# A change to a kernel

A Trainium2 kernel in Tile for eight cores. Each change is traced through the code before it is run; then its result is given, and at the end why.

## The inputs

From the reference program:

~~~python
D_MODEL = 1024
BATCH = 1
SEQ = 256
DEPTH = 2
GRID_W = 64
CTX_LEN = 256
EPS = 1e-6
GLA_HEADS = 4
GLA_DK = 64
GLA_DV = 128
GLA_GATE_RANK = 16
GLA_GATE_NORM = 16.0
GLA_CHUNK = 64
MLA_HEADS = 4
MLA_NOPE = 128
MLA_ROPE = 64
MLA_V = 128
MLA_Q_RANK = 256
MLA_KV_RANK = 128
MLA_SCALE = (MLA_NOPE + MLA_ROPE) ** -0.5
ROPE_BASE = 10000.0
Q_BLOCK = 128
GLA_QK_W = GLA_HEADS * GLA_DK
GLA_V_W = GLA_HEADS * GLA_DV
MLA_V_W = MLA_HEADS * MLA_V
D_MIX = GLA_V_W + MLA_V_W
IN_PARTS = (('gla_q', GLA_QK_W), ('gla_k', GLA_QK_W), ('gla_v', GLA_V_W),
            ('gla_gf', GLA_GATE_RANK), ('gla_gb', GLA_GATE_RANK), ('gla_r', GLA_V_W),
            ('mla_cq', MLA_Q_RANK), ('mla_ckv', MLA_KV_RANK), ('mla_kr', MLA_ROPE))
D_IN = sum(w for _, w in IN_PARTS)
ALL_PARTS = tuple(n for n, _ in IN_PARTS)
CTX_STATE_PARTS = ('gla_k', 'gla_v', 'gla_gf', 'gla_gb', 'mla_ckv', 'mla_kr')
D_FF_DENSE = 2816
N_EXPERTS = 8
TOP_K = 2
D_FF_EXPERT = 3584
N_MOE = DEPTH // 2
def setup_float32(seed: int = 0) -> dict:
    key = jax.random.key(0)
    ks = iter(jax.random.split(key, 32))
    nrm = lambda shape, scale: jax.random.normal(next(ks), shape, jnp.float32) * scale
    gain = lambda shape: 1.0 + 0.02 * jax.random.normal(next(ks), shape, jnp.float32)
    D = D_MODEL
    return {
        'x': nrm((BATCH, SEQ, D), 1.0),
        'c': nrm((BATCH, D), 1.0),
        'ctx': nrm((BATCH, CTX_LEN, D), 1.0),
        'c_ctx': nrm((D,), 1.0),
        'w_mod': nrm((DEPTH, D, 6 * D), 0.5 * D ** -0.5),
        'b_mod': nrm((DEPTH, 6 * D), 0.02),
        'ln1_g': gain((DEPTH, D)),
        'ln2_g': gain((DEPTH, D)),
        'w_in': nrm((DEPTH, D, D_IN), D ** -0.5),
        'w_gla_g2': nrm((DEPTH, 2, GLA_GATE_RANK, GLA_QK_W), GLA_GATE_RANK ** -0.5),
        'b_gla_g2': nrm((DEPTH, 2, GLA_QK_W), 0.1),
        'gla_norm_g': gain((DEPTH, GLA_DV)),
        'mla_q_norm_g': gain((DEPTH, MLA_Q_RANK)),
        'w_uq': nrm((DEPTH, MLA_Q_RANK, MLA_HEADS * (MLA_NOPE + MLA_ROPE)), MLA_Q_RANK ** -0.5),
        'mla_kv_norm_g': gain((DEPTH, MLA_KV_RANK)),
        'w_ukv': nrm((DEPTH, MLA_KV_RANK, MLA_HEADS * (MLA_NOPE + MLA_V)), MLA_KV_RANK ** -0.5),
        'w_out': nrm((DEPTH, D_MIX, D), D_MIX ** -0.5),
        'ffn_w_gate': nrm((N_DENSE, D, D_FF_DENSE), D ** -0.5),
        'ffn_w_up': nrm((N_DENSE, D, D_FF_DENSE), D ** -0.5),
        'ffn_w_down': nrm((N_DENSE, D_FF_DENSE, D), D_FF_DENSE ** -0.5),
        'router_w': nrm((N_MOE, D, N_EXPERTS), D ** -0.5),
        'exp_w_gate': nrm((N_MOE, N_EXPERTS, D, D_FF_EXPERT), D ** -0.5),
        'exp_w_up': nrm((N_MOE, N_EXPERTS, D, D_FF_EXPERT), D ** -0.5),
        'exp_w_down': nrm((N_MOE, N_EXPERTS, D_FF_EXPERT, D), D_FF_EXPERT ** -0.5),
        'final_norm_g': gain((D,)),
    }
def setup_float32(seed=0):
    import zlib
    import numpy as np
    out = dict(_drawn_inputs(seed))
    spreads = {}
    factors = {'ln1_g': 4.993,
     'ln2_g': 4.263,
     'b_gla_g2': 4.007,
     'gla_norm_g': 6.498,
     'mla_q_norm_g': 8.0,
     'mla_kv_norm_g': 8.0,
     'final_norm_g': 2.855}
    for name, (base, spread) in spreads.items():
        noise = np.random.default_rng([zlib.crc32(name.encode()), seed]).standard_normal(out[name].shape)
        drawn = base * np.exp(spread * noise) if base else spread * noise
        out[name] = jnp.asarray(drawn.astype(out[name].dtype))
    for name, factor in factors.items():
        out[name] = (out[name] * factor).astype(out[name].dtype)
    return out
def setup_inputs():
    return {k: jnp.asarray(v).astype(jnp.bfloat16) for k, v in setup_float32(0).items()}
~~~

## The kernel

This version passes the check below. Parts that the changes do not touch are left out, as marked.

~~~python
import math
import ml_dtypes
import numpy as np
import concourse.bass as bass
from concourse import mybir
BF = mybir.dt.bfloat16
F16 = mybir.dt.float16
F32 = mybir.dt.float32
FR = mybir.dt.float32r
I32 = mybir.dt.int32
A = mybir.AluOpType
ACT = mybir.ActivationFunctionType
AX = mybir.AxisListType
SH8 = ("core_a", "core_b", "hbm")
SH4 = ("core_b", "hbm")
SHA = ("core_a", "core_b")
EPS = 1e-6
SCALE = 192.0 ** -0.5
KB = 1024
E40 = 2.0 ** 57
def input_shard_spec():
    return {
# ... lines 23 to 34 left out
(C_I, C_EQ, C_EK, C_TF, C_TB, C_RF, C_RB, C_ONE, C_D, C_ROT, C_HF, C_HB, C_U, C_IO) = range(14)
N_FR = 12
N_CONST = 15
# ... lines 38 to 72 left out
def kernel(tc, ins, outs):
    nc = tc.nc
    V, S, T, GP, SP = nc.vector, nc.scalar, nc.tensor, nc.gpsimd, nc.sync
    G = [list(range(8))]
    SYNC = mybir.DependencyInfo(mybir.DependencyClass.Sync, mybir.DependencyReason.DATA)
# ... lines 78 to 80 left out
    with sp_cm as sp, ar_cm as ar, ps_cm as pp, tc.manual_schedule():
        def at(slot, shape, dt, name, off=0):
            return ar.tile(shape, dt, name=name, offset=slot * 8 * KB + off)
        def bank(dt=F32):
            return pp.tile([128, 512 if dt in (F32, FR) else 1024], dt, name="bank", tag="bank")
        def mm(out, lhsT, rhs, start, stop):
            return T.matmul(out, lhsT=lhsT, rhs=rhs, start=start, stop=stop)
        gate = [None]
        def dma(eng, out, in_):
            i = eng.dma_start(out=out, in_=in_)
            if gate[0] is not None:
                tc.add_manual_dep(i.ins, gate[0].ins.name, SYNC, reason="keep the DMA queue free for exchanges")
            return i
# ... lines 94 to 100 left out
        tmr = sp.tile([128, 2, 1024], BF, name="tmr")
        tmc = sp.tile([128, 2, 8], F32, name="tmc")
        rc7 = [sp.tile([128, 8, 2, 32], F16, name=f"rc7_{i}") for i in range(4)]
        outall = sp.tile([128, 2, 2, 512], BF, name="outall")
        crow = sp.tile([16, 128], BF, name="crow")
# ... lines 106 to 116 left out
        identb = sp.tile([128, 128], BF, name="identb")
        GP.memset(identb[:], 1.0)
        GP.affine_select(out=identb[:], in_=identb[:], pattern=[[-1, 128]], compare_op=A.is_equal, fill=0.0,
                         base=0, channel_multiplier=1)
        w0 = at(5, [128, 8, 512], FR, "w0")
        GP.memset(w0[:, :, 448:512].bitcast(F32), 0.0)
        wg2b = sp.tile([128, 2, 128], BF, name="wg2b")
        GP.memset(wg2b[:], 0.0)
        vr1 = sp.tile([128, 128], BF, name="vr1")
        vr2 = sp.tile([18, 128], BF, name="vr2")
# ... lines 127 to 129 left out
        cod = sp.tile([128, 512], FR, name="cod")
        V.memset(cod[:].bitcast(F32), 1.0)
        epsc = sp.tile([128, 1], F32, name="epsc")
        V.memset(epsc[:], EPS)
        junkw = sp.tile([128, 512], BF, name="junkw")
        V.memset(junkw[:], 0.0)
        def warm(n, w=512, ps=None):
            ps = bank() if ps is None else ps
            for i in range(n * 512 // w):
                mm(ps[:, 0:w], junkw[:, 0:128], junkw[:, 0:w], i == 0, i == n * 512 // w - 1)
            return ps
        psc = bank(BF)
        T.transpose(psc[:, 0:16], crow[:], identb[0:16, 0:16])
        cT = sp.tile([128, 16], F32, name="cT")
        V.tensor_copy(cT[:], psc[:, 0:16])
        csg = sp.tile([128, 16], F32, name="csg")
# ... lines 146 to 150 left out
        c4 = sp.tile([128, 8, 4], F16, name="c4")
# ... lines 152 to 154 left out
        def mod_mm(psv, w, t0, t1):
            for t in range(t0, t1):
                for k in range(8):
                    mm(psv[:, t, :], w[:, k, t * 128:(t + 1) * 128], c4[:, k, :], k == 0, k == 7)
        def mod_sum(psv, ntile, o):
            sb = sp.tile([128, ntile, 2], F32, name=f"ms{ntile}")
            V.tensor_copy(sb[:], psv[:, :, 2:4])
            return V.tensor_tensor(o, psv[:, :, 0:2], sb[:], A.add)
        allrecv = [rc0[:], rcm[0][:], rcm[1][:], h2all[:], hall[:], tmr[:], tmc[:], outall[:]] + \
            [t[:] for t in rc1[0] + rc1[1] + rc3 + rc7]
        with tc.collective(replica_groups=G, shared_outs=allrecv, sems=31) as cc:
            semi = iter(cc.sems)
            def send(dst, src, **kw):
                s = next(semi)
                n = cc.remote_dma_broadcast_einops(dst, src, remote_sem=s, **kw)
                return dst, s, n
            def recv(h):
                dst, s, n = h
                cc.wait_inc(s, n, acquire=[dst])
            ss = sp.tile([128, 4], F32, name="ss")
            rs = sp.tile([128, 4], F32, name="rs")
            rsh = sp.tile([128, 4], F16, name="rsh")
            rsl = sp.tile([128, 4], F32, name="rsl")
            dg = actf[:].rearrange("p a c -> p (a c)")[:, 0:1024].rearrange("p (t h c) -> p t h c", t=4, h=2)
            def squares(c):
                a_, b_ = 2 * c, 2 * c + 1
                junk = at(19, [128, 1024], BF, f"junk{a_}")
                S.activation(junk[:], xt[:, a_, :], ACT.Square, accum_out=ss[:, a_:a_ + 1])
                junk = at(19, [128, 1024], BF, f"junk{b_}", off=2048)
                return V.scalar_tensor_tensor(junk[:], xt[:, b_, :], 1.0, xt[:, b_, :], A.mult, A.mult,
                                              accum_out=ss[:, b_:b_ + 1])
            def rstds(c):
                s2 = slice(2 * c, 2 * c + 2)
                S.activation(rs[:, s2], ss[:, s2], ACT.Ln, scale=1.0 / 1024, bias=epsc[:])
                S.activation(rs[:, s2], rs[:, s2], ACT.Exp, scale=-0.5)
                V.tensor_copy(rsh[:, s2], rs[:, s2])
                V.tensor_tensor(rsl[:, s2], rs[:, s2], rsh[:, s2], A.subtract)
# ... lines 192 to 196 left out
            m0 = sp.tile([128, 2, 2], F32, name="m0")
# ... lines 198 to 210 left out
            def load_win(l, dst, sel):
                v = ins["w_in"][l].rearrange("(k p) c -> p k c", p=128)
                for i in sel:
                    dma(SP, dst[:, :, dst_[i]:dst_[i] + wid[i]], v[:, :, bass.ds(offs[i], wid[i])])
# ... lines 215 to 225 left out
            cbt = sp.tile([128, N_CONST * 128], BF, name="cbt")
# ... lines 227 to 233 left out
            cs = sp.tile([128, 512], F32, name="cs")
# ... lines 235 to 247 left out
            def load_ffn():
                dma(SP, wfg, ins["ffn_w_gate"][0].rearrange("(k p) c -> p k c", p=128))
                dma(SP, wfu, ins["ffn_w_up"][0].rearrange("(k p) c -> p k c", p=128))
                dma(SP, wfd[:, 0:2, :], ins["ffn_w_down"][0, 0:256].rearrange("(k p) c -> p k c", p=128))
                dma(SP, wfd[0:96, 2, :], ins["ffn_w_down"][0, 256:352])
# ... lines 253 to 256 left out
            for e in range(2):
                for i in range(3):
                    for kind, v in (("g", gv[e]), ("u", uv[e])):
                        for h in range(2):
                            ks = slice(4 * h, 4 * h + 4)
                            pieces.append((e * 7 + i * 2 + (kind == "u"), 0, kind, e, i, [128, 8, 512],
                                           v[:, ks, i * 512:(i + 1) * 512], ks))
                pieces.append((e * 7 + 6, 0, "g", e, 3, [128, 8, 256], gv[e][:, :, 1536:1792], slice(0, 8)))
                pieces.append((e * 7 + 6, 4 * KB, "u", e, 3, [128, 8, 256], uv[e][:, :, 1536:1792], slice(0, 8)))
            for i in range(4):
                for e in range(2):
                    for h in range(2):
                        ks = slice(7 * h, 7 * h + 7)
                        pieces.append((14 + 2 * i + e, 0, "d", e, i, [128, 14, 256],
                                       dv[e][:, ks, i * 256:(i + 1) * 256], ks))
            etile = {}
            done = [0]
            def load_pieces(cnt, g=None):
                gate[0] = g
                for n, off, kind, e, i, shape, src, sl in pieces[done[0]:done[0] + cnt]:
                    if (kind, e, i) not in etile:
                        etile[kind, e, i] = at(slots[n], shape, BF, f"e{kind}{e}{i}", off=off)
                    dma(SP, etile[kind, e, i][:, sl, :], src)
                done[0] += cnt
# ... lines 281 to 288 left out
            vT1 = sp.tile([128, 128], F32, name="vT1")
            vT2 = sp.tile([128, 16], F32, name="vT2")
# ... lines 291 to 293 left out
            b1[0] = sp.tile([128, 8, 2], F32, name="b1_0")
            a1[0] = sp.tile([128, 8, 2], F32, name="a1_0")
# ... lines 296 to 298 left out
            tmpa = sp.tile([128, 8, 2], F32, name="tmpa")
# ... lines 300 to 305 left out
            cst = sp.tile([128, N_FR * 128], FR, name="cst")
            cb = lambda i, n=1: cst[:, i * 128:(i + n) * 128]
            cbf = lambda i, n=1: cbt[:, i * 128:(i + n) * 128]
            wg2r = sp.tile([128, 2, 128], FR, name="wg2r")
            GP.tensor_copy(w0[:, :, 384:448], wi0[:, :, 384:448])
            GP.tensor_copy(w0[:, :, 0:128], wi0[:, :, 0:128])
            GP.tensor_copy(wg2r[:], wg2b[:])
            GP.tensor_copy(cst[:], cbt[:, 0:N_FR * 128])
            GP.tensor_copy(w0[:, :, 128:256], wi0[:, :, 128:256])
            wkvr = sp.tile([128, 2, 256], FR, name="wkvr")
            wuqr = sp.tile([128, 2, 2, 128], FR, name="wuqr")
            wr2 = sp.tile([128, 2, 2, 128], FR, name="wr2")
            GP.tensor_copy(w0[:, :, 256:384], wi0[:, :, 256:384])
            def fold_kv(eng, l):
                eng.tensor_scalar(wkvr[:, l, :], wukvb[:, l, :], vT2[:, 14 + l:15 + l], None, A.mult)
            def fold_q(eng, l):
                for k in range(2):
                    g = vT2[:, 10 + 2 * l + k:11 + 2 * l + k]
                    eng.tensor_scalar(wuqr[:, l, k, :], wuqb[:, l, k, 0:128], g, None, A.mult)
                    eng.tensor_scalar(wr2[:, l, k, 0:64], wuqb[:, l, k, 128:192], g, None, A.mult)
                    src = wuqb[:, l, k, 128:192].rearrange("p (h a d) -> p h a d", h=2, a=2)
                    dst = wr2[:, l, k, 64:128].rearrange("p (h a d) -> p h a d", h=2, a=2)
                    eng.tensor_scalar(dst[:, :, 0, :], src[:, :, 1, :], g, -1.0, A.mult, A.mult)
                    eng.tensor_scalar(dst[:, :, 1, :], src[:, :, 0, :], g, None, A.mult)
            wi1 = at(15, [128, 8, 512], BF, "wi1")
            rtb = sp.tile([128, 8, 8], BF, name="rtb")
            h0 = at(3, [128, 8, 512], FR, "h0")
            def norm0():
                psv2 = bank(BF)
                for c in range(2):
                    for f0 in range(0, 8, 2):
                        ps = bank()
                        for f in (f0, f0 + 1):
                            for t in range(2):
                                o = ps[:, (f - f0) * 256 + t * 128:(f - f0) * 256 + (t + 1) * 128]
                                xs = xt[:, 2 * c + t, f * 128:(f + 1) * 128]
                                mm(o, xs, dg[:, 2 * c + t, 0, :], True, False)
                                mm(o, xs, dg[:, 2 * c + t, 1, :], False, True)
                        for f in (f0, f0 + 1):
                            src = ps[:, (f - f0) * 256:(f - f0 + 1) * 256]
                            dst = h0[:, f, c * 256:(c + 1) * 256]
                            if (f // 2) % 2 == 0:
                                V.tensor_scalar(dst, src, a1[0][:, f, c:c + 1], b1[0][:, f, c:c + 1], A.mult, A.add)
                            else:
                                S.activation(dst, src, ACT.Identity, scale=a1[0][:, f, c:c + 1], bias=b1[0][:, f, c:c + 1])
                T.transpose(psv2[:, 0:16], vr2[0:16, :], identb[0:16, 0:16])
                V.tensor_copy(vT2[:], psv2[:, 0:16])
            ones = cb(C_ONE)
            onesb = cbf(C_ONE)
            identh = sp.tile([128, 128], F16, name="identh")
            V.tensor_copy(identh[:], identb[:])
            c80 = sp.tile([128, 1], F32, name="c80")
            V.memset(c80[:], 80.0)
            lsc = sp.tile([128, 1], F32, name="lsc")
            V.memset(lsc[:], math.log(SCALE))
            mixs = [sp.tile([128, 8, 64], F16, name="mix0"), sp.tile([128, 8, 32], F16, name="mix1")]
            mr = [sp.tile([128, 4, 2], F32, name="mr0"), sp.tile([128, 6, 2], F32, name="mr1")]
            mrs = sp.tile([128, 6, 2], F32, name="mrs")
            SC = 16
            def scr(i, nm, dt=F32, w=512):
                return ar.tile([128, w], dt, name=nm, offset=int(SC * 8 * KB + i * 2 * KB))
            def proj(ps, w, c, h, n, mid=None):
                for a_ in range(0, n, 256):
                    for k in range(8):
                        mm(ps[:, a_:a_ + 256], w[:, k, c:c + 128], h(k, a_, a_ + 256), k == 0, k == 7)
                    if mid is not None and a_ == 0:
                        mid()
            def mods(i):
                t0, n = (0, 4) if i == 0 else (4, 6)
                psv = bank()[:, 0:4 * n].rearrange("p (t c) -> p t c", c=4)
                for t in range(n):
                    for k in range(8):
                        mm(psv[:, t, :], wmr[:, k, (t0 + t) * 128:(t0 + t + 1) * 128], c4[:, k, :], k == 0, k == 7)
                def total():
                    V.tensor_copy(mrs[:, 0:n, :], psv[:, :, 2:4])
                    V.tensor_tensor(mr[i][:], psv[:, :, 0:2], mrs[:, 0:n, :], A.add)
                return total
            def send_mods(i):
                return send(rcm[i][:], mr[i][:], repeat="R p t c -> S p R t c")
            def gla(l, h, w, nq):
                L = f"g{l}"
                nb = nq // 128
                v4 = lambda t: t[:].rearrange("p (b d) -> p b d", d=128)
                n4 = lambda t: t[:, 0:nq].rearrange("p (b d) -> p b d", d=128)
                gF = scr(3, L + "gF", FR)
                gB = scr(4, L + "gB", FR)
                SS = scr(10, L + "SS", FR)
                ss3 = SS[:].rearrange("p (c d) -> p c d", d=128)
                ss3f = SS[:].bitcast(F32).rearrange("p (c d) -> p c d", d=128)
                seqf = [2, 3, 0, 1]
                seqb = [3, 2, 1, 0]
                V.memset(gF[:].bitcast(F32), 0.0)
                V.memset(gB[:].bitcast(F32), 0.0)
                def half(ps, c, a_):
                    for k in range(8):
                        mm(ps[:, a_:a_ + 256], w[:, k, c:c + 128], h(k, a_, a_ + 256), k == 0, k == 7)
# ... lines 402 to 404 left out
                half(psA, 384, 256)
                S.copy(cod[0:32, :], psA[0:32, :])
                half(psB, 0, 256)
                qk = scr(5, L + "qk", FR)
# ... lines 409 to 412 left out
                lse = scr(1, L + "lse")
                S.activation(lse[:], psP[:], ACT.Abs)
                S.activation(lse[:], lse[:], ACT.Exp, scale=-1.0)
                S.activation(lse[:], lse[:], ACT.Ln, bias=1.0)
                mn = scr(2, L + "mn")
                V.tensor_scalar(mn[:], psP[:], 0.0, None, A.min)
                V.tensor_tensor(v4(gF)[:, :, 0:64], v4(mn)[:, :, 0:64], v4(lse)[:, :, 0:64], A.subtract)
                V.tensor_tensor(v4(gB)[:, :, 64:128], v4(mn)[:, :, 64:128], v4(lse)[:, :, 64:128], A.subtract)
                psVt, psD, psq, psk2 = bank(), bank(), bank(), bank()
                half(psVt, 128, 0)
                mm(psq[:, 0:nq], cb(C_EQ), qk[:, 0:nq], True, True)
                mm(psk2[:, 0:nq], cb(C_EK), qk[:, 0:nq], True, True)
                half(psVt, 128, 256)
                vt = scr(12, L + "vt", FR)
                S.copy(vt[:], psVt[:])
                half(psD, 256, nq - 256)
                psX = bank()
                for b in range(nb):
                    c = slice(b * 128, (b + 1) * 128)
                    mm(psX[:, c], v4(gF)[:, b, :], cb(C_HF), True, False)
                    mm(psX[:, c], v4(gB)[:, b, :], cb(C_HB), False, True)
                ps3, psk, psV, ps2 = bank(), bank(), bank(), bank()
                mm(v4(ps3)[:, :, 0:64], cb(C_RF), v4(gF)[:, :, 0:64], True, True)
                mm(v4(ps3)[:, :, 64:128], cb(C_RB), v4(gB)[:, :, 64:128], True, True)
                for b in range(4):
                    mm(psk[:, b * 128:(b + 1) * 128], qk[:, b * 128:(b + 1) * 128], cb(C_EK), True, True)
                for b in range(4):
                    mm(psV[:, b * 128:(b + 1) * 128], vt[:, b * 128:(b + 1) * 128], cb(C_I), True, True)
                eq = scr(1, L + "eq")
                ek = scr(0, L + "ek")
                S.activation(eq[:, 0:nq], psX[:, 0:nq], ACT.Exp, scale=1.0 / 16)
                S.activation(ek[:, 0:nq], psX[:, 0:nq], ACT.Exp, scale=-1.0 / 16)
                e3 = scr(7, L + "e3")
                S.activation(e3[:], ps3[:], ACT.Exp, scale=1.0 / 16)
                vv = scr(9, L + "vv", FR)
                S.copy(vv[:], psV[:])
                qt = scr(14, L + "qt", FR)
                kt = scr(13, L + "kt", FR)
                V.scalar_tensor_tensor(qt[:, 0:nq], eq[:, 0:nq], E40, psq[:, 0:nq], A.min, A.mult)
                V.scalar_tensor_tensor(kt[:, 0:nq], ek[:, 0:nq], E40, psk2[:, 0:nq], A.min, A.mult)
                kh = scr(8, L + "kh", FR)
                V.tensor_tensor(kh[:], psk[:], e3[:], A.mult)
                for b in range(nb):
                    c = slice(b * 128, (b + 1) * 128)
                    mm(ps2[:, c], v4(gF)[:, b, :], cb(C_TF), True, False)
                    mm(ps2[:, c], v4(gB)[:, b, :], cb(C_TB), False, True)
                if nq == 256:
                    mm(ps2[:, 510:512], v4(gF)[:, 3, :], cb(C_TF)[:, 126:128], True, True)
                    mm(ps2[:, 256:258], v4(gB)[:, 2, :], cb(C_TB)[:, 0:2], True, True)
                e2 = scr(6, L + "e2")
                S.activation(e2[:, 0:nq], ps2[:, 0:nq], ACT.Exp, scale=1.0 / 16)
                if nq == 256:
                    S.activation(e2[64:128, 256:258], ps2[64:128, 256:258], ACT.Exp, scale=1.0 / 16)
                    S.activation(e2[0:64, 510:512], ps2[0:64, 510:512], ACT.Exp, scale=1.0 / 16)
                bd = scr(11, L + "bd", F32, w=8)
                for i in range(2):
                    f, b = seqf[i + 1] * 128 + 127, seqb[i + 1] * 128
                    GP.tensor_copy(bd[0:64, i:i + 1], e2[0:64, f:f + 1])
                    GP.tensor_copy(bd[64:128, i:i + 1], e2[64:128, b:b + 1])
                pf, pb = bank(), bank()
                for c in range(nq // 256 - 1, -1, -1):
                    for p_, z in ((pf, slice(0, 64)), (pb, slice(64, 128))):
                        for b in (2 * c, 2 * c + 1):
                            x = slice(b * 128, (b + 1) * 128)
                            mm(p_[:, x], kt[z, x], qt[z, x], True, True)
                kv = bank()
                for i in range(3):
                    for z, sq_ in ((slice(0, 64), seqf), (slice(64, 128), seqb)):
                        mm(kv[z, i * 128:(i + 1) * 128], v4(kh)[:, sq_[i], z], v4(vv)[:, sq_[i], :], True, True)
                lr = scr(12, L + "lr")
                S.copy(ss3[:, 1, :], kv[:, 0:128])
                if nq > 256:
                    half(psD, 256, 0)
                S.activation(lr[:, 0:nq], psD[:, 0:nq], ACT.Relu, bias=c80[:])
                S.activation(lr[:, 0:nq], lr[:, 0:nq], ACT.Exp, scale=-1.0, bias=c80[:])
                S.activation(lr[:, 0:nq], lr[:, 0:nq], ACT.Ln, bias=1.0)
                S.activation(lr[:, 0:nq], lr[:, 0:nq], ACT.Exp, scale=-1.0)
                am_ = [scr(7, L + "amf", FR), scr(3, L + "amb", FR)]
                qh = scr(4, L + "qh", FR)
                qhb = scr(15, L + "qhb", FR)
                def states():
                    GP.memset(qhb[0:64, 0:nq].bitcast(F32), 0.0)
                    if nq > 256:
                        V.tensor_tensor(qh[:, 0:nq], psq[:, 0:nq], e2[:, 0:nq], A.mult)
                        GP.tensor_copy(qhb[64:128, 0:nq], qh[64:128, 0:nq])
                        GP.memset(qh[64:128, 0:nq].bitcast(F32), 0.0)
                    else:
                        GP.memset(qh[64:128, 0:nq].bitcast(F32), 0.0)
                        V.tensor_tensor(qh[0:64, 0:nq], psq[0:64, 0:nq], e2[0:64, 0:nq], A.mult)
                        V.tensor_tensor(qhb[64:128, 0:nq], psq[64:128, 0:nq], e2[64:128, 0:nq], A.mult)
                    V.scalar_tensor_tensor(ss3[:, 2, :], ss3f[:, 1, :], bd[:, 0:1], kv[:, 128:256], A.mult, A.add)
                    V.scalar_tensor_tensor(ss3[:, 3, :], ss3f[:, 2, :], bd[:, 1:2], kv[:, 256:384], A.mult, A.add)
                def masked(c):
                    for t, p, i in ((am_[0], pf, C_TF), (am_[1], pb, C_TB)):
                        x = slice(c * 256, (c + 1) * 256)
                        V.tensor_tensor(t[:, x].rearrange("p (b d) -> p b d", d=128), p[:, x].rearrange(
                            "p (b d) -> p b d", d=128), cbf(i).unsqueeze(1).to_broadcast([128, 2, 128]), A.mult)
                rg = scr(14, L + "rg")
                sq = scr(5, L + "sq", FR)
                ln_ = scr(2, L + "ln")
                po = {}
                def outs_(c):
                    po[c] = bank()
                    for b in (2 * c, 2 * c + 1):
                        x = slice(b * 128, (b + 1) * 128)
                        o = po[c][:, (b % 2) * 128:(b % 2 + 1) * 128]
                        i, j = seqf.index(b), seqb.index(b)
                        if i:
                            mm(o, ss3[:, i, :], qh[:, x], True, False)
                        if j:
                            mm(o, ss3[:, j, :], qhb[:, x], not i, False)
                        mm(o, v4(vv)[:, b, :], am_[0][:, x], False, False)
                        mm(o, v4(vv)[:, b, :], am_[1][:, x], False, True)
                    S.activation(sq[:, c * 256:(c + 1) * 256], po[c][:, 0:256], ACT.Square)
                def norms(c):
                    x = slice(c * 256, (c + 1) * 256)
                    V.tensor_tensor(rg[:, x], po[c][:, 0:256], rg[:, x], A.mult)
                    psR = bank()
                    mm(psR[:, 0:256], ones, sq[:, x], True, True)
                    S.activation(ln_[:, x], psR[:, 0:256], ACT.Ln, scale=1.0 / 128, bias=epsc[:])
                    S.activation(ln_[:, x], ln_[:, x], ACT.Exp, scale=-0.5)
                def mixed(c):
                    x = slice(c * 256, (c + 1) * 256)
                    t3 = lambda t: t[:, x].rearrange("p (s i) -> p s i", i=32)
                    V.tensor_tensor(mixs[l][:].rearrange("p s (c i) -> p c s i", i=32)[:, c], t3(rg), t3(ln_), A.mult)
                gate_out = lambda: V.scalar_tensor_tensor(rg[:, 0:nq], psD[:, 0:nq], vT2[:, 8 + l:9 + l], lr[:, 0:nq],
                                                          A.mult, A.mult)
                if nq > 256:
                    masked(1)
                    states()
                    outs_(1)
                    masked(0)
                    warm(3, ps=ps3)
                else:
                    warm(4, ps=ps3)
                    masked(0)
# ... lines 549 to 555 left out
                if nq > 256:
# ... lines 557 to 559 left out
                    total()
                else:
                    warm(4, ps=ps3)
                mixed(0)
            def mla(l, h, w, nq):
                L = f"m{l}"
                nblk = nq // 128
                if l == 0:
                    fold_kv(V, 0)
                    fold_q(V, 0)
                    fold_kv(GP, 1)
                    fold_q(GP, 1)
                psA, psB, psC0, psS = bank(), bank(), bank(), bank()
                half = lambda ps, c, a_: [mm(ps[:, a_:a_ + 256], w[:, k, c:c + 128], h(k, a_, a_ + 256), k == 0, k == 7)
# ... lines 574 to 579 left out
                half(psB, 384, 256)
                mm(psS[:], ones, sqk[:], True, True)
                rk = scr(1, L + "rk")
                S.activation(rk[:], psS[:], ACT.Ln, scale=1.0 / 128, bias=epsc[:])
# ... lines 584 to 592 left out
                psK, psKn = bank(), bank()
                mm(psK[:], cb(C_ROT), krs[:], True, True)
                latent = lambda: V.tensor_tensor(ckn[:], psA[:], rk[:], A.mult)
                if nq > 256:
# ... lines 597 to 602 left out
                up = lambda: mm(psKn[:], wkvr[:, l, 0:128], ckn[:], True, True)
                for i, p_ in enumerate(psC1):
                    for k in range(8):
                        mm(p_[:, 0:256], w[:, k, 256:384], h(k, i * 256, i * 256 + 256), k == 0, k == 7)
                    if i == 0:
                        up()
                Kn = scr(6, L + "Kn", FR)
                S.copy(Kn[:], psKn[:])
                kx = scr(4, L + "kx", FR)
                V.tensor_tensor(kx[:], psK[:], cs[:], A.mult)
                for i, p_ in enumerate(psC1):
                    V.tensor_copy(cq1[:, i * 256:i * 256 + 256], p_[:, 0:256])
                mm(psK2[:], cb(C_D), kx[:], True, True)
                K2 = scr(5, L + "K2", FR)
                S.copy(K2[:], psK2[:])
                cq, sqq = [cq0, cq1], [sq0, sq1]
                psQn, psQr = bank(), bank()
# ... lines 620 to 626 left out
                for a_ in range(0, nq, 256):
                    S.copy(Qn[:, a_:a_ + 256], psQn[:, a_:a_ + 256])
                S.activation(sq1[:, 0:nq], cq1[:, 0:nq], ACT.Square)
                sc, mxs, Ps = {}, {}, {}
                k0 = lambda b: 0 if b < 2 else 256
                def score(b):
                    q = slice(b * 128, (b + 1) * 128)
                    p = bank()
                    n = 512 - k0(b)
                    mm(p[:, 0:n], Qn[:, q], Kn[:, k0(b):512], True, False)
                    mm(p[:, 0:n], Q2[:, q], K2[:, k0(b):512], False, True)
                    sc[b] = p
                score(0)
                psq = bank()
                for b in range(nblk):
                    for j in range(2):
                        mm(psq[:, 2 * b:2 * b + 2], sqq[j][:, b * 128:(b + 1) * 128], onesb[:, 0:2], j == 0, j == 1)
                rq = scr(12, L + "rq", F32, w=8)
                S.activation(rq[:, 0:2 * nblk], psq[:, 0:2 * nblk], ACT.Ln, scale=1.0 / 256, bias=epsc[:])
                S.activation(rq[:, 0:2 * nblk], rq[:, 0:2 * nblk], ACT.Exp, scale=-0.5, bias=lsc[:])
                def rowmax(b):
                    n = 512 - k0(b)
                    mx = sp.tile([128, 4], F32, name=L + f"mx{b}", tag=f"mx{b}")
                    V.reduce_max(mx[:, 0:1], sc[b][:, 0:n], axis=AX.X)
                    V.tensor_scalar(mx[:, 1:2], mx[:, 0:1], rq[:, 2 * b:2 * b + 1], -1.0, A.mult, A.mult)
                    P = scr([15, 15.5, 0, 0.5][b], L + f"P{b}", F16)
                    S.activation(P[:, 0:n], sc[b][:, 0:n], ACT.Exp, scale=rq[:, 2 * b:2 * b + 1], bias=mx[:, 1:2],
                                 accum_out=mx[:, 2:3])
                    mxs[b], Ps[b] = mx, P
                def norm(b):
                    n = 512 - k0(b)
                    mx, P = mxs[b], Ps[b]
                    V.reciprocal(mx[:, 3:4], mx[:, 2:3])
                    dn = scr([3, 3.25, 3.5, 3.75][b], L + f"dn{b}", F16, w=128)
                    V.tensor_scalar(dn[:], identh[:], mx[:, 3:4], None, A.mult)
                    dns[b] = dn
                dns = {}
                pT = {}
                def trans(b):
                    psT = bank()
                    nkb = (512 - k0(b)) // 128
                    for j in range(nkb):
                        mm(psT[:, j * 128:(j + 1) * 128], Ps[b][:, j * 128:(j + 1) * 128], dns[b][:], True, True)
                    PT = scr([2, 2.5, 1, 1.5][b], L + f"PT{b}", F16)
                    (S.copy if b in (0, 3) else V.tensor_copy)(PT[:, 0:nkb * 128], psT[:, 0:nkb * 128])
                    pT[b] = PT
                psO = {}
                mv = mixs[l][:].rearrange("p s (c i) -> p c s i", i=32)
                def pv(b):
                    c = b // 2
                    if c not in psO:
                        psO[c] = warm(2) if c == 0 else bank()
                    q = slice((b % 2) * 128, (b % 2) * 128 + 128)
                    nkb = (512 - k0(b)) // 128
                    for j in range(nkb):
                        vb = k0(b) // 128 + j
                        mm(psO[c][:, q], Vt[:, vb * 128:(vb + 1) * 128], pT[b][:, j * 128:(j + 1) * 128], j == 0, j == nkb - 1)
                    if b % 2:
                        (S.copy if c else V.tensor_copy)(mv[:, c], psO[c][:, 0:256].rearrange("p (s i) -> p s i", i=32))
                Vt = scr(7, L + "Vt", F16)
                psVv = bank()
# ... lines 688 to 691 left out
                rowmax(0)
                S.copy(Vt[:], psVv[:])
                warm(3, ps=psq)
                rowmax(1)
                norm(0)
# ... lines 697 to 716 left out
            def mixing(l, h, w, nq):
                with tc.If(pid < 4) as cmp:
                    gla(l, h, w, nq)
                with cmp.Else():
                    mla(l, h, w, nq)
            x4 = lambda t: t.rearrange("p f (c i) -> p f c i", i=32)
            def bch(ap, fs, c):
                return ap[:, fs, 0:c].unsqueeze(3).to_broadcast([128, fs.stop - fs.start, c, 32])
            HALF = [slice(0, 4), slice(4, 8)]
            QUART = [slice(2 * i, 2 * i + 2) for i in range(4)]
            def gated_add(x, pss, g, nt, nm):
                c = nt // 32
                t = sp.tile([128, 8, nt], F32, name=nm + "t", tag="nxa")
                sq = sp.tile([128, 8, nt], BF, name=nm + "sq", tag="nsq")
                def add(fs):
                    V.tensor_tensor(x[:, fs, :], x[:, fs, :], t[:, fs, :], A.add)
                    S.activation(sq[:, fs, :], x[:, fs, :], ACT.Square)
                for i, fs in enumerate(QUART):
                    V.tensor_tensor(x4(t[:, fs, :]), x4(pss[i]), bch(g, fs, c), A.mult)
                    if i:
                        add(QUART[i - 1])
                add(QUART[3])
                return sq
            def gated_norm(x, pss, g, nt, nm):
                sq = gated_add(x, pss, g, nt, nm)
                ps = bank()
                for f in range(8):
                    mm(ps[:, 0:nt], onesb, sq[:, f, :], f == 0, f == 7)
                r = sp.tile([128, nt], F32, name=nm + "rstd", tag="nrstd")
                S.activation(r[:], ps[:, 0:nt], ACT.Ln, scale=1.0 / 1024, bias=epsc[:])
                S.activation(r[:], r[:], ACT.Exp, scale=-0.5)
                return r
            def modulate(out, x, r, nt, a, b, nm, after=None):
                c = nt // 32
                xa = sp.tile([128, 8, nt], F32, name=nm + "xa", tag="nxa")
                for i, fs in enumerate(HALF):
                    V.tensor_tensor(x4(xa[:, fs, :]), x4(x[:, fs, :]), bch(a, fs, c), A.mult)
                last = None
                for i, fs in enumerate(QUART):
                    V.tensor_tensor(xa[:, fs, :], xa[:, fs, :], r[:].unsqueeze(1).to_broadcast([128, 2, nt]), A.mult)
                    last = V.tensor_tensor(x4(out[:, fs, :]), x4(xa[:, fs, :]), bch(b, fs, c), A.add)
                    if after:
                        after(i, fs)
                return last
            norm0()
            load_ffn()
            mixing(0, lambda k, a, b: h0[:, k, a:b], w0, 512)
            def out_proj(l, nt, after=None):
                hs_ = []
                last = None
                mx = mixs[l][:].rearrange("p s t -> p (s t)")
                n = 8 * nt
                for p in range(4):
                    pt = scr(4 + p, f"op{l}_{p}", F16, w=2 * n)
                    for f2 in range(2):
                        f = 2 * p + f2
                        pd = bank()
                        mm(pd[:, 0:n], wout[l][:, f * 128:(f + 1) * 128], mx, True, True)
                        last = (S.copy if f2 == 0 else V.tensor_copy)(pt[:, f2 * n:(f2 + 1) * n], pd[:, 0:n])
                    hs_.append(send(rc1[l][p][:], pt[:].rearrange("p (f s c) -> p f s c", f=2, s=8),
                                    rearrange="R p f S c -> S p R f c"))
                if after:
                    after(last)
                return hs_
            def gather_sum(hs_, rc, nt, sel=range(4)):
                px = []
                for p in sel:
                    ps = bank()
                    px.append(ps[:, 0:2 * nt].rearrange("p (f t) -> p f t", t=nt))
                    recv(hs_[p])
                    for r_ in range(8):
                        mm(px[-1], identh[:], rc[p][:, r_, :, :], r_ == 0, r_ == 7)
                return px
            GP.memset(wi1[:, :, 448:512], 0.0)
            he = [send_mods(0)]
            hop = out_proj(0, 64, lambda last: load_pieces(2, last))
            xres = sp.tile([128, 8, 64], F32, name="xres0")
            psx = bank(BF)
            for f in range(8):
                T.transpose(psx[:, f * 64:(f + 1) * 64], xo[:, f * 128:(f + 1) * 128], identb[0:64, 0:64])
            S.copy(xres[:].rearrange("p f t -> p (f t)"), psx[:, 0:512])
            recv(he[0])
            mod = {}
            mtile = sp.tile([128, 80, 2], F32, name="mtile")
# ... lines 801 to 806 left out
            def gain(l, p, gcol, nm):
                o = sp.tile([128, 8, 2], F32, name=nm)
                V.scalar_tensor_tensor(o[:], mod[l, p], 1.0, bc2(vT1[:, gcol:gcol + 8], 8), A.add, A.mult)
                return o
# ... lines 811 to 815 left out
            h2 = sp.tile([128, 8, 64], F16, name="h2s0", tag="hsend")
# ... lines 817 to 819 left out
            def send_h2(i, fs):
                hs_.append(send(h2all[:, i], h2[:, fs, :], repeat="R p f c -> S p R f c"))
            warm(11)
            last = modulate(h2, x1, r, 64, a2[0], mod[0, 3], "n2_0", send_h2)
            d = mtile[:, 32:80, :]
            recv(he[1])
# ... lines 826 to 835 left out
            g2 = [mod[0, 5], mod[1, 5]]
            gate[0] = last
            load_win(1, wi1, [0, 1, 2, 3, 4])
            dma(SP, wout[1][:], ins["w_out"][1])
            dma(SP, rtb[:], ins["router_w"][0].rearrange("(k p) e -> p k e", p=128))
            load_pieces(7, last)
            MT = [128, 128, 96]
            h2k = lambda k: h2all[:, k // 2, :, k % 2, :]
# ... lines 844 to 849 left out
            for ft in range(3):
                m = MT[ft]
                pg, pu = (pg0, pu0) if ft == 0 else (bank(), bank())
                if ft:
                    for ps, w in ((pg, wfg), (pu, wfu)):
                        for k in range(8):
                            mm(ps[0:m, :], w[:, k, ft * 128:ft * 128 + m], h2k(k), k == 0, k == 7)
                sg = scr(ft, f"sg{ft}")
                S.activation(sg[0:m, :], pg[0:m, :], ACT.Silu)
                V.tensor_tensor(actf[0:m, ft, :], pu[0:m, :], sg[0:m, :], A.mult)
            S.preload_act_table_set("natural_log_exp_and_others")
            hp = []
            lastc = None
            for p in range(4):
                pt = scr(4 + p, f"part{p}", F16, w=1024)
                for f2 in range(2):
                    f = 2 * p + f2
                    pd = bank()
                    for ft in range(3):
                        m = MT[ft]
                        mm(pd[:], wfd[0:m, ft, f * 128:(f + 1) * 128], actf[0:m, ft, :], ft == 0, ft == 2)
                    lastc = (S.copy if f2 == 0 else V.tensor_copy)(pt[:, f2 * 512:(f2 + 1) * 512], pd[:])
                hp.append(send(rc3[p][:], pt[:].rearrange("p (f s c) -> p f s c", f=2, s=8),
                               rearrange="R p f S c -> S p R f c"))
                if p == 3:
                    load_pieces(2, lastc)
            px = gather_sum(hp, rc3, 64)
            x2 = x1
            r = gated_norm(x2, px, g2[0], 64, "r1")
            h1 = sp.tile([128, 8, 64], F16, name="h1s", tag="hsend")
            hs_ = []
            def send_h1(i, fs):
                hs_.append(send(hall[:, i], h1[:, fs, :], repeat="R p f c -> S p R f c"))
            warm(17)
            last = modulate(h1, x2, r, 64, a1[1], b1[1], "n1_1", send_h1)
            load_pieces(11, last)
            def hx(k, a, b):
                c, r0_, r1_ = a // 256, (a % 256) // 32, (a % 256) // 32 + (b - a) // 32
                return hall[:, k // 2, r0_:r1_, k % 2, c * 32:(c + 1) * 32]
            for h in hs_:
                recv(h)
            mixing(1, hx, wi1, 256)
            def after_op1(last):
                load_pieces(3, last)
            hop = out_proj(1, 32, after_op1)
            warm(4)
# ... lines 896 to 899 left out
            xa = sp.tile([128, 8, 32], F32, name="xa2", tag="nxa")
            hb = sp.tile([128, 8, 32], BF, name="hb")
            hh = sp.tile([128, 8, 32], F16, name="hh")
            V.tensor_tensor(x4(xa[:]), x4(x3), bch(a2[1], slice(0, 8), 1), A.mult)
            for fs in HALF:
                V.tensor_tensor(xa[:, fs, :], xa[:, fs, :], r[:].unsqueeze(1).to_broadcast([128, 4, 32]), A.mult)
                V.tensor_tensor(x4(hh[:, fs, :]), x4(xa[:, fs, :]), bch(b2[1], fs, 1), A.add)
                GP.tensor_tensor(x4(hb[:, fs, :]), x4(xa[:, fs, :]), bch(b2[1], fs, 1), A.add)
            psl = bank()[0:32, 0:8]
            for f in range(8):
                mm(psl, hh[:, f, :], rtb[:, f, :], f == 0, f == 7)
            m8 = sp.tile([32, 8], F32, name="m8")
            ee = sp.tile([32, 8], F32, name="ee")
            den = sp.tile([32, 1], F32, name="den")
            cmb = sp.tile([32, 8], F32, name="cmb")
# ... lines 915 to 922 left out
            for h in range(2):
                pst = bank(BF)
                for f in range(4):
                    T.transpose(pst[0:32, f * 128:(f + 1) * 128], hb[:, 4 * h + f, :], identb[:])
                tml = (V.tensor_copy if h else S.copy)(tm[:, h * 512:(h + 1) * 512], pst[0:32, 0:512])
            htm = send(tmr[:], tm[:], repeat="R (j q) c -> S (R q) j c", sizes={"j": 2})
            S.preload_act_table_set("silu_and_others")
# ... lines 930 to 934 left out
            MS = 16
            def msc(off, shape, dt, nm):
                return ar.tile(shape, dt, name=nm, offset=MS * 8 * KB + off)
            ex = pid // 2 * 2
            msk = sp.tile([128, 2, 2], BF, name="msk")
            mskf = sp.tile([128, 2, 2], F32, name="mskf")
            V.tensor_scalar(msk[:], tmc[:, :, bass.ds(ex, 2)], 0.0, None, A.is_gt)
            V.tensor_copy(mskf[:], msk[:])
            psp = eb[7]
            mm(psp[:, 4:6], onesb, msk[:, 0, :], True, False)
            mm(psp[:, 4:6], onesb, msk[:, 1, :], False, True)
            mm(psp[:, 0:2], cbf(C_U), msk[:, 0, :], True, True)
            mm(psp[:, 2:4], cbf(C_U), msk[:, 1, :], True, False)
            mm(psp[:, 2:4], onesb, msk[:, 0, :], False, True)
            cnt = sp.tile([128, 4], I32, name="cnt")
            V.tensor_scalar(cnt[:, 0:2], psp[:, 4:6], 16.0, None, A.max)
            big = sp.tile([128, 2], F32, name="big")
# ... lines 952 to 955 left out
            pos = sp.tile([128, 2, 2], F32, name="pos")
# ... lines 957 to 960 left out
            def select(dst, e, val):
                for j in range(2):
                    V.tensor_scalar(dst[e][:, j, :], iota, pos[:, j, e:e + 1], val[:, j, e:e + 1], A.is_equal, A.mult)
# ... lines 964 to 979 left out
            def dmm(r, out, lhsT, rhs, start, stop):
                return T.matmul(out.shape_from_register(srs[r]), lhsT=lhsT, rhs=rhs.shape_from_register(srs[r]),
                                start=start, stop=stop)
            recv(htm)
            hs = [msc((4 + 4 * e) * KB, [128, 8, 256], BF, f"hs{e}") for e in range(2)]
            def gather(e):
                for f in range(0, 8, 2):
                    ps = eb[4 * e + f // 2]
                    for f2 in range(2):
                        for j in range(2):
                            dmm(e, ps[:, f2 * 256:(f2 + 1) * 256], tmr[:, j, (f + f2) * 128:(f + f2 + 1) * 128],
                                sel[e][:, j, :], j == 0, j == 1)
                    o, i = hs[e][:, f:f + 2, :], ps[:].rearrange("p (f c) -> p f c", f=2)
                    if f % 4:
                        r = csr[mybir.EngineType.Activation][e]
                        S.activation(o.shape_from_register(r), i.shape_from_register(r), ACT.Copy)
                    else:
                        r = csr[mybir.EngineType.DVE][e]
                        V.tensor_copy(o.shape_from_register(r), i.shape_from_register(r))
# ... lines 999 to 1002 left out
            cw = sp.tile([128, 2, 2], F32, name="cw")
            def weights():
                V.tensor_copy(cw[:], tmc[:, :, bass.ds(ex, 2)])
                select(selw, 0, cw)
            am = [msc((12 + 7 * e) * KB, [128, 14, 256], BF, f"am{e}") for e in range(2)]
            nb_ = 0
            for e in range(2):
                for a_ in range(7):
# ... lines 1011 to 1026 left out
                    if q == 1 or a_ == 6:
                        load_pieces(min(4 if q else 2, 44 - done[0]))
            S.preload_act_table_set("natural_log_exp_and_others")
            swt = [msc((30 + e) * KB, [128, 2, 256], BF, f"swt{e}") for e in range(2)]
# ... lines 1031 to 1039 left out
            DB = [eb[4], eb[5], eb[0], eb[3]]
            cps = [S.copy, V.tensor_copy]
            def down(u):
                f, e = u // 2, u % 2
                py = DB[u % 4]
                for k in range(14):
                    dmm(e, py[:, 0:256], etile["d", e, f // 2][:, k, f % 2 * 128:(f % 2 + 1) * 128], am[e][:, k, :],
                        k == 0, k == 13)
                yst[u] = msc(4 * KB + u % 4 * 512, [128, 256], BF, f"yst{u}")
                cps[u % 2](yst[u][:], py[:, 0:256])
            def turn(u):
                e = u % 2
                pt = eb[6 + u % 2]
                mm(pt[:, 0:128], yst[u][:, 0:128], identb[:], True, True)
                dmm(2, pt[:, 128:256], yst[u][:, 128:256], identb[:], True, True)
                ysl[u] = msc(6 * KB + u % 4 * 512, [128, 256], BF, f"ysl{u}")
                cps[1 - u % 2](ysl[u][:], pt[:, 0:256])
# ... lines 1057 to 1078 left out
            t4 = sp.tile([128, 8, 32], F32, name="t4", tag="nxa")
            sq = sp.tile([128, 8, 32], BF, name="sq4", tag="nsq")
            xb = sp.tile([128, 8, 32], BF, name="xb")
            psf = bank()
            psts = [bank(BF), bank(BF)]
            def turn_out(f):
                T.transpose(psts[f // 4][0:32, f % 4 * 128:(f % 4 + 1) * 128], xb[:, f, :], identb[:])
# ... lines 1086 to 1099 left out
            rf = sp.tile([32, 1], F32, name="rf")
# ... lines 1101 to 1116 left out
~~~

## The check

Each version is built for the chip and then run in the instruction-level simulator with its race detector on. The run must end, and the outputs must be finite and agree with the reference within bounds. A version can fail by a data race, a semaphore race, a deadlock, NaN or inf, wrong values, a read of memory that it has not written, or a refusal by the build. The simulator fills memory that was never written with NaN and refuses most reads of bytes that still belong to an earlier tile. Tile gives a tile its slot at its first write; tiles of one tag take their slots in the order in which the code first writes them, while other ready work may be reordered; a deadlock over slots is found when the kernel is built.

## Change 1, to the kernel above

~~~diff
--- before.py
+++ after.py
@@ -425,6 +425,9 @@
                 half(psVt, 128, 256)
                 vt = scr(12, L + "vt", FR)
                 S.copy(vt[:], psVt[:])
+                if nq == 256:
+                    qc = sp.tile([128, 256], F32, name="qc", tag="nxa")
+                    S.copy(qc[64:128, :], psq[64:128, 0:256])
                 half(psD, 256, nq - 256)
                 psX = bank()
                 for b in range(nb):
@@ -452,13 +455,27 @@
                 V.scalar_tensor_tensor(kt[:, 0:nq], ek[:, 0:nq], E40, psk2[:, 0:nq], A.min, A.mult)
                 kh = scr(8, L + "kh", FR)
                 V.tensor_tensor(kh[:], psk[:], e3[:], A.mult)
-                for b in range(nb):
-                    c = slice(b * 128, (b + 1) * 128)
-                    mm(ps2[:, c], v4(gF)[:, b, :], cb(C_TF), True, False)
-                    mm(ps2[:, c], v4(gB)[:, b, :], cb(C_TB), False, True)
-                if nq == 256:
-                    mm(ps2[:, 510:512], v4(gF)[:, 3, :], cb(C_TF)[:, 126:128], True, True)
-                    mm(ps2[:, 256:258], v4(gB)[:, 2, :], cb(C_TB)[:, 0:2], True, True)
+                def start_sums():
+                    for b in range(nb):
+                        c = slice(b * 128, (b + 1) * 128)
+                        mm(ps2[:, c], v4(gF)[:, b, :], cb(C_TF), True, False)
+                        mm(ps2[:, c], v4(gB)[:, b, :], cb(C_TB), False, True)
+                    if nq == 256:
+                        mm(ps2[:, 510:512], v4(gF)[:, 3, :], cb(C_TF)[:, 126:128], True, True)
+                        mm(ps2[:, 256:258], v4(gB)[:, 2, :], cb(C_TB)[:, 0:2], True, True)
+                pf, pb = bank(), bank()
+                def pairs():
+                    for c in range(nq // 256 - 1, -1, -1):
+                        for p_, z in ((pf, slice(0, 64)), (pb, slice(64, 128))):
+                            for b in (2 * c, 2 * c + 1):
+                                x = slice(b * 128, (b + 1) * 128)
+                                mm(p_[:, x], kt[z, x], qt[z, x], True, True)
+                if nq > 256:
+                    start_sums()
+                    pairs()
+                else:
+                    pairs()
+                    start_sums()
                 e2 = scr(6, L + "e2")
                 S.activation(e2[:, 0:nq], ps2[:, 0:nq], ACT.Exp, scale=1.0 / 16)
                 if nq == 256:
@@ -469,12 +486,6 @@
                     f, b = seqf[i + 1] * 128 + 127, seqb[i + 1] * 128
                     GP.tensor_copy(bd[0:64, i:i + 1], e2[0:64, f:f + 1])
                     GP.tensor_copy(bd[64:128, i:i + 1], e2[64:128, b:b + 1])
-                pf, pb = bank(), bank()
-                for c in range(nq // 256 - 1, -1, -1):
-                    for p_, z in ((pf, slice(0, 64)), (pb, slice(64, 128))):
-                        for b in (2 * c, 2 * c + 1):
-                            x = slice(b * 128, (b + 1) * 128)
-                            mm(p_[:, x], kt[z, x], qt[z, x], True, True)
                 kv = bank()
                 for i in range(3):
                     for z, sq_ in ((slice(0, 64), seqf), (slice(64, 128), seqb)):
@@ -499,7 +510,7 @@
                     else:
                         GP.memset(qh[64:128, 0:nq].bitcast(F32), 0.0)
                         V.tensor_tensor(qh[0:64, 0:nq], psq[0:64, 0:nq], e2[0:64, 0:nq], A.mult)
-                        V.tensor_tensor(qhb[64:128, 0:nq], psq[64:128, 0:nq], e2[64:128, 0:nq], A.mult)
+                        GP.tensor_tensor(qhb[64:128, 0:nq], qc[64:128, 0:nq], e2[64:128, 0:nq], A.mult)
                     V.scalar_tensor_tensor(ss3[:, 2, :], ss3f[:, 1, :], bd[:, 0:1], kv[:, 128:256], A.mult, A.add)
                     V.scalar_tensor_tensor(ss3[:, 3, :], ss3f[:, 2, :], bd[:, 1:2], kv[:, 256:384], A.mult, A.add)
                 def masked(c):
@@ -508,7 +519,7 @@
                         V.tensor_tensor(t[:, x].rearrange("p (b d) -> p b d", d=128), p[:, x].rearrange(
                             "p (b d) -> p b d", d=128), cbf(i).unsqueeze(1).to_broadcast([128, 2, 128]), A.mult)
                 rg = scr(14, L + "rg")
-                sq = scr(5, L + "sq", FR)
+                sq = scr(5, L + "sq", BF)
                 ln_ = scr(2, L + "ln")
                 po = {}
                 def outs_(c):
@@ -528,7 +539,7 @@
                     x = slice(c * 256, (c + 1) * 256)
                     V.tensor_tensor(rg[:, x], po[c][:, 0:256], rg[:, x], A.mult)
                     psR = bank()
-                    mm(psR[:, 0:256], ones, sq[:, x], True, True)
+                    mm(psR[:, 0:256], onesb, sq[:, x], True, True)
                     S.activation(ln_[:, x], psR[:, 0:256], ACT.Ln, scale=1.0 / 128, bias=epsc[:])
                     S.activation(ln_[:, x], ln_[:, x], ACT.Exp, scale=-0.5)
                 def mixed(c):
@@ -772,7 +783,7 @@
                         f = 2 * p + f2
                         pd = bank()
                         mm(pd[:, 0:n], wout[l][:, f * 128:(f + 1) * 128], mx, True, True)
-                        last = (S.copy if f2 == 0 else V.tensor_copy)(pt[:, f2 * n:(f2 + 1) * n], pd[:, 0:n])
+                        last = (S.copy if f2 else V.tensor_copy)(pt[:, f2 * n:(f2 + 1) * n], pd[:, 0:n])
                     hs_.append(send(rc1[l][p][:], pt[:].rearrange("p (f s c) -> p f s c", f=2, s=8),
                                     rearrange="R p f S c -> S p R f c"))
                 if after:
@@ -868,7 +879,7 @@
                     for ft in range(3):
                         m = MT[ft]
                         mm(pd[:], wfd[0:m, ft, f * 128:(f + 1) * 128], actf[0:m, ft, :], ft == 0, ft == 2)
-                    lastc = (S.copy if f2 == 0 else V.tensor_copy)(pt[:, f2 * 512:(f2 + 1) * 512], pd[:])
+                    lastc = (S.copy if f2 else V.tensor_copy)(pt[:, f2 * 512:(f2 + 1) * 512], pd[:])
                 hp.append(send(rc3[p][:], pt[:].rearrange("p (f s c) -> p f s c", f=2, s=8),
                                rearrange="R p f S c -> S p R f c"))
                 if p == 3:
~~~

### Trace

1. Hunks in order.
 - Hunk 1: for nq == 256, a new `qc` `[128, 256]` F32 in `sp`, tag `nxa`; ScalarE copies `psq[64:128, 0:256]` into its partitions 64 to 127.
 - Hunk 2: the `ps2` matmuls go into `start_sums()` and the `pf`/`pb` matmuls into `pairs()`, both ahead of `e2`. For nq 512 the sums come first, for nq 256 the pairs do.
 - Hunk 3: the old place of `pf`, `pb` is deleted.
 - Hunk 4: in `states()`, nq 256, `qhb[64:128]` is written by `GP.tensor_tensor` from `qc` and `e2` in place of VectorE from `psq`.
 - Hunks 5 and 6: `sq` in arena position 5 becomes BF, and its reduction takes `onesb`.
 - Hunks 7 and 8: the copy engines of `out_proj` and of the FFN down loop swap, so `last` and `lastc` become ScalarE instructions.

2. `qc`, bytes written against bytes read. The write covers partitions 64..127, columns 0..255. The only read is `qc[64:128, 0:nq]` under nq == 256, the same bytes. Partitions 0..63 are never written and never read. Both lines stand under nq == 256: the copy by its own `if`, the read in the `else` of `if nq > 256`, and nq is only 512 or 256. No unwritten byte is reached.

3. Source of `qc`. `mm(psq[:, 0:nq], cb(C_EQ), qk[:, 0:nq], True, True)` fills all 128 rows of columns 0..255 before the copy in the code, and the copy depends on it. Later readers of `psq` are the `qt` instruction and the `qh[0:64]` product on VectorE. Could ScalarE and VectorE read that bank at once, a collision by the Trainium skill's PSUM page? The two are accesses to one bank of one tile, which Tile serializes for two engines; besides, `qt` waits for `eq`, which ScalarE issues after the `qc` copy, and the skill describes ScalarE as strict FIFO. Tile's dependency is the line that orders them.

4. Tag `nxa`. Its other tiles include `t` of `gated_add` (`[128, 8, 64]` F32, 2048 bytes), `xa` of `modulate`, `xa2` and `t4`. `qc` needs 1024 bytes, so the slot does not grow. First writes around it: `n1_1xa` in `modulate(h1, ...)`, then `qc` inside `mixing(1, ...)`, then the `t` of the next `gated_add`. Does anything still use `n1_1xa` after `qc`? Its last reader is the final `V.tensor_tensor(x4(out...))` of that modulate, traced before `mixing(1)`. Does `qc` hold up what follows? Its last reader is the GP product in `states()`, which needs `qc` and `e2`, both inside `gla`. So even with one slot the chain runs forward with no cycle. The number of slots is in unprinted lines, and the argument does not need it.

5. The branch: `qc` lives only under `tc.If(pid < 4)`. The Else branch has `sp` tiles too (`mx{b}`), but no access to `qc`. Later `nxa` users are traced after the If, a discrete scheduling unit, and wait on its release.

6. `GP.tensor_tensor` legality. Operands: `qhb` (arena 15, FR), `qc` (`sp`), `e2` (arena 6, F32). None is PSUM, which GpSimd cannot touch; this is what the copy is for. All three start at partition 64, shape `[64, 256]`. The output keeps dtype FR for the matmul `mm(o, ss3[:, j, :], qhb[:, x], ...)`. `e2[:, 0:nq]` is written over 256 columns first. The value is the same fp32 product.

7. GpSimd neighbours. Before it: memset of `qhb[0:64]` and of `qh[64:128]`. The page on GPSIMD warns that consecutive Pool instructions are no barrier between cores. The product reads `qc` and `e2`, written by ScalarE, and writes `qhb[64:128]`, which the memset does not touch. No core reads another's output. The PE read of `qhb` waits for both writers through Tile.

8. PSUM slots with the new order, taking eight banks. First writes by the printed lines: `psVt`, `psq`, `psk2`, `psD`, `psX`, `ps3`, `psk`, `psV` make eight. Before the next one is written, `vt` frees `psVt`. Long-lived are `psD` (to `gate_out`), `psq` (to `states`) and `ps3` (to `warm(..., ps=ps3)`).

9. nq 256: now `pf`, `pb`, then `ps2`, then `kv`. Free for them: `psVt` (after `vt`), `psX` (after `ek`), `psk2` (after `kt`), `psk` (after `kh`), `psV` (after `vv`), five banks for four tiles. Each release is a ScalarE or VectorE instruction traced ahead of `pairs()` and fed only by earlier matmuls. Does any wait on `ps2`? `qt`, `kt` and `kh` take `eq`, `ek`, `e3`, from `psX` and `ps3`; none does. Live after `kv`: `psD`, `psq`, `ps3`, `pf`, `pb`, `ps2`, `kv`, seven, and `e2` frees `ps2` before the first `po[c]`. No slot cycle.

10. nq 512: TensorE order is `ps2`, `pf`, `pb`, `kv` as before; the lines formerly between were ScalarE and GP ones. `pf` and `pb` need not count on the release of `ps2`: the five banks of step 9 suffice.

11. Operands of moved matmuls. `pairs()` reads `kt` and `qt`, written just above. For nq 256, c = 0 only, b = 0 and 1, columns 0..255, all written. For nq 512, c = 1 then 0 covers 512. `start_sums()` reads `gF` and `gB` (arena 3 and 4) before `amb` and `qh` are written there. Row tile 0..63 writes `pf` and 64..127 writes `pb`, separate banks, so the row-tile hazard of the PSUM page does not arise. Inside `ps2` each start/stop group ends before the next opens, so the clearing of bits hurts nobody.

12. `sq` in BF. Arena position 5 is 2048 bytes; the tile takes 1024. `po[c]` columns 0..255 go to `sq` columns of chunk c, and the matmul reads the same columns. `onesb = cbf(C_ONE)` is BF in `cbt`, so both operands are bf16 and accumulation stays fp32 in PSUM. Does rounding matter? Each positive square errs by at most about 2^-9, hence the mean too, and the rsqrt by half, about 0.1 %. There is no `accum_out`. The bf16 exponent range equals that of fp32. Small against outputs that come from bf16 work.

13. Swapped copies. `f2 == 0` goes to VectorE, `f2 == 1` to ScalarE; the two halves of `pt` are disjoint, and each `send` follows both copies. `last` and `lastc` are still the trip f = 7. The gate only adds a Sync edge from a DMA to a ScalarE instruction fed by earlier matmuls. Slot releases of DMA targets are tracked apart from it. No cycle.

14. Weighing. Omitted lines (402–404, 409–412, 549–555) hide the first banks and the nq 256 call of `states()`; nothing printed conflicts. The riskiest new access is the GP product on `qc`, closed by `S.copy(qc[64:128, :], psq[64:128, 0:256])`; next is the bank order in step 9, closed by the earlier `vt`, `ek`, `kt`, `kh`, `vv` reads. The forecast is that the version passes.

Verdict before the run: it passes the check (chance of passing: 88 in 100).

### Result

The version passed the check.

## Why change 1 passed

A near version deadlocked:

~~~text
concourse.bass_interp.DeadlockException: Deadlock detected!
Tile g1qt_1562 (needed by I-1564, InstTensorScalarPtr from kernel.py::454) is waiting for a slot of tag 'offset=159744 bytes=2048 bufs=1 align_bytes=32' of pool 'arena' (bufs=1); live tiles on the bytes of that tag's free slots: g1qc_1525.
If tiles on the same bytes must be live at the same time, give one of them other bytes, for example with offset= or a larger ring window.
Core 0, ins I-1565, InstTensorScalarPtr from kernel.py::455 deadlocked waiting for instruction I-1564, InstTensorScalarPtr from kernel.py::454 to start in instruction I-1565
[cut]
~~~

From that version to this one:

~~~diff
--- before.py
+++ after.py
@@ -427,5 +427,5 @@
                 S.copy(vt[:], psVt[:])
                 if nq == 256:
-                    qc = scr(14.5, L + "qc", F32, w=256)
+                    qc = sp.tile([128, 256], F32, name="qc", tag="nxa")
                     S.copy(qc[64:128, :], psq[64:128, 0:256])
                 half(psD, 256, nq - 256)
~~~

The easiest place to break was where `qc` lives. ScalarE fills it early, and its only reader is `GP.tensor_tensor(qhb[64:128, 0:nq], qc[64:128, 0:nq], e2[64:128, 0:nq], A.mult)` in `states()`. For nq 256 that reader needs `e2`, which needs `ps2`. `ps2` is written by `start_sums()`, which is issued after `pairs()`, and `pairs()` reads `qt`. So `qc` has to stay live past the writing of `qt`.

The near version used `scr(14.5, ...)`: offset 16·8192 + 14.5·2048 = 160768, 1024 bytes, up to 161792. `qt = scr(14, ...)` takes 159744 to 161792, so `qc` sat on its upper half. The message says so: `g1qt_1562` waits for `offset=159744 bytes=2048`, with `g1qc_1525` live. I-1564 could not start, and I-1565 waited behind it. The rest of the circle, `qt` to `pairs()` to `start_sums()` to `e2` to the reader of `qc`, is read from the code; the message does not print it.

`qc = sp.tile([128, 256], F32, name="qc", tag="nxa")` takes the tile out of the arena. The preceding printed `nxa` tile, `n1_1xa`, has its last reader in `modulate` before `mixing(1, ...)`, and later ones come after the If. The rule, that a tile waits until live tiles on its bytes are released, is in the message.

The trace in hindsight. One figure proves false: bf16 keeps 7 fraction bits, so rounding a square errs by up to about 2^-8, not the 2^-9 of step 12, and the rsqrt by up to about 0.2 %, not 0.1 %; the conclusion of that step stands. Step 4 decided it: the earlier `nxa` tile is finished before `qc`, and nothing needed to reach the reader of `qc` waits on a later `nxa` tile. Step 9 holds on recount: five banks for the four tiles `pf`, `pb`, `ps2`, `kv`. Step 14 named the GP product as riskiest; the near run shows the lifetime of its input was the sharper risk.

The pass settles, for the simulator only, the bank order, the GP operands, the bf16 squares of step 12 and the copy swap. Step 8 assumed eight banks, and step 14 relied on the left-out call of `states()`. Nothing here was run on a chip.

To carry over. When a PSUM value is copied early for a late reader, compute the byte range of the copy's tile and list every tile first written on those bytes between the copy and that reader. If the reader depends on one of them, the slots deadlock.
